# A change to a kernel

A Trainium2 kernel in raw Bass. Each change is traced through the code before it is run; then its result is given, and at the end why.

## The inputs

From the reference program:

~~~python
D_MODEL = 1024
BATCH = 1
SEQ = 256
DEPTH = 2
GRID_W = 64
HEAD_DIM = 128
ATTN_WIDTH = D_MODEL
N_HEADS = ATTN_WIDTH // HEAD_DIM
N_KV_HEADS = 2
GROUP = N_HEADS // N_KV_HEADS
KV_WIDTH = N_KV_HEADS * HEAD_DIM
Q_BLOCK = 128
ROPE_THETA = 10000.0
ROPE_HALF = HEAD_DIM // 2
POOL_WINDOWS = (2, 4, 8, 16)
N_POOL_GROUPS = 4
POOL_WIDTH = D_MODEL // 2
POOL_GROUP_DIM = POOL_WIDTH // N_POOL_GROUPS
IN_COLS = ATTN_WIDTH + 2 * KV_WIDTH + POOL_WIDTH + 2 * D_MODEL
N_PEER_HEADS = 8
PEER_QUERY_DIM = 512
SUBKEY_DIM = PEER_QUERY_DIM // 2
N_KEYS = 128
N_EXPERTS = N_KEYS * N_KEYS
PEER_TOPK = 16
TOKEN_BLOCK = 128
N_ADA = 6
EPS = 1e-6
CTX_LEN = 256
N_HEADS_2 = 16
HEAD_DIM_2 = D_MODEL // N_HEADS_2
D_FF = 2816
N_MIXERS = 2
NA_KH_MAX = 8
NA_KW = 16
NA_QC = 16
NA_KBW = 2 * NA_KW
CONV_W = 3
ROPE_BASE = 10000.0
N_MOD = 9
N_NA_LAYERS = (DEPTH + N_MIXERS - 1) // N_MIXERS
N_CONV_LAYERS = DEPTH // N_MIXERS
DN_ALPHA = (2.0 * DEPTH) ** 0.25
LN_EPS = 1e-6
def setup_inputs(seed=0):
    out = dict(first_inputs(seed))
    for name, value in second_inputs(seed + 1).items():
        if name != "x":
            out[name + "_2"] = value
    return out
def setup_inputs(seed=0):
    import zlib
    import numpy as np
    out = dict(_drawn_inputs(seed))
    spreads = {}
    factors = {'ada_b': 3.935,
     'norm_mix_w': 3.745,
     'q_norm_w': 8.0,
     'k_norm_w': 8.0,
     'pool_scale': 4.09,
     'norm_ffn_w': 2.795,
     'ctx_2': 200.0,
     'ada_b_2': 4.44,
     'na_rpb_2': 64.0,
     'c_ctx_2': 8.0}
    for name, (base, spread) in spreads.items():
        noise = np.random.default_rng([zlib.crc32(name.encode()), seed]).standard_normal(out[name].shape)
        drawn = base * np.exp(spread * noise) if base else spread * noise
        out[name] = jnp.asarray(drawn.astype(out[name].dtype))
    for name, factor in factors.items():
        out[name] = (out[name] * factor).astype(out[name].dtype)
    return out
~~~

## The kernel

This version passes the check below. Parts that the changes do not touch are left out, as marked.

~~~python
from collections import namedtuple
import numpy as np
import concourse.bass as bass
from concourse import mybir
from concourse.alu_op_type import AluOpType as ALU
F32 = mybir.dt.float32
F32R = mybir.dt.float32r
U32 = mybir.dt.uint32
ACT = mybir.ActivationFunctionType
AX = mybir.AxisListType
P = 128
D = 1024
KT = D // P
T = 256
TT = T // P
DEPTH = 2
GRID_W = 64
EPS = 1e-6
HEADS, KV_HEADS, HEAD_DIM = 8, 2, 128
# ... lines 20 to 22 left out
ROW_UNITS = 12
# ... lines 24 to 26 left out
HEADS2, HEAD_DIM2 = 16, 64
# ... lines 28 to 50 left out
        at = (8, 9, 11, 12, 13, 15, 16, 18, 20, 23, 25, 28, 30) if l == 0 else \
# ... lines 52 to 74 left out
def plan():
# ... lines 76 to 103 left out
    add("na_o", KT, True)
# ... lines 105 to 131 left out
    for name, units, split, source, groups in rows:
        before = ROW_UNITS if name.startswith("w_in") else 0
        out[name] = Stage(name, units, split, source, place[name, 0], s, r, g - before)
# ... lines 135 to 147 left out
def operands_made():
# ... lines 149 to 152 left out
    order += [(name, KT) for name in ("ffn.0.0", "ffn.0.0.x", "kv_ctx", "qkv", "na_o", "ffn.0.1", "ffn.1.0", "conv_in",
# ... lines 154 to 159 left out
BOUNDARIES = ("na_o", "ffn.0.1", "ffn.1.0", "conv_o", "ffn.1.1")
NORM_OF = {"na_o": (0, 1), "ffn.0.1": (0, 2), "ffn.1.0": (1, 0), "conv_o": (1, 1), "ffn.1.1": (1, 2)}
def column_places():
    at, out = 0, {}
# ... lines 164 to 167 left out
TABLES = [("ident", P), ("iota", P), ("cos1", T), ("sin1", T), ("inv_count", POOL_GROUPS * T),
          ("cos2", T), ("sin2", T), ("cos2_q", T), ("sin2_q", T), ("swap2", P), ("mask", GRID_W)]
def table_places():
    at, out = 0, {}
# ... lines 172 to 183 left out
        self.at = {}
    def __call__(self, name, k=1):
        self.at[name] = self.at.get(name, 0) + k
        return self.at[name]
def build(nc, ctx, stream, columns, tables, x_in, ctx_in, rpb, c_rows, norm_rows, head_rows, h_spill, c_spill, gate_spill, out):
    stages, order, place, spans, folded_units, fold_at, _ = plan()
    fold_after = folds_after()
    made = operands_made()
# ... lines 192 to 195 left out
    def sem(name):
        return ctx.enter_context(nc.semaphore(name))
    X = sb("X", [P, KT, T])
    XHL = sb("XHL", [P, KT, 2, T], F32R)
    XH, XL = XHL[:, :, 0, :], XHL[:, :, 1, :]
# ... lines 201 to 215 left out
    c_rows_at = side[:, 0:2 * D]
    c_query = side[:, 0:D].rearrange("p (n w) -> p n w", w=D // 2)
# ... lines 218 to 223 left out
    ident = sb("ident", [P, P])
# ... lines 225 to 230 left out
        at = 72 * DEPTH if side else 72 * l
# ... lines 232 to 236 left out
    c_kept = sb("c_kept", [P, 2, D // 2])
    small = sb("small", [P, 64])
    UNREAD = 62
    XT = X[:, :, :].rearrange("p k t -> p (k t)").rearrange("p (n w) -> p n w", w=D)
# ... lines 241 to 244 left out
    def stat(at, n=1):
        return small[:, at:at + n]
    TOTAL, LOCAL, SPREAD, APART, BETWEEN, MEAN, VARIANCE, DEVIATION, INVERSE, OFFSET = (0, 4, 8, 12, 14, 16, 18, 20, 22, 24)
    banks = [ctx.enter_context(nc.psum_tensor(f"bank{i}", [P, 512], F32)) for i in range(8)]
    def A(at, n):
        return arena[:, at:at + n]
    def tiles(at, n, w=T):
# ... lines 252 to 255 left out
        at = col_at[name][0]
# ... lines 257 to 266 left out
    QUERY, SCORES, REPL, CAND, CREPL, EQ, PICK = 0, 8192, 12288, 14336, 16384, 18432, 20480
    VALS, IDXU, IDXF = 22528, 22784, 23040
    TOPV, TOPU, TOPA, TOPB, TMPU = 23296, 23424, 23552, 23680, 24192
    CHOICES = 24320
    CANDIDATES = 4 * TOPK + 4 * (TOPK - 4)
    DECODE, DECODED = 25088, 25088 + 5 * P
    CTX, BIAS, X2, TAB2, RMS2 = 0, 2048, 10240, 14336, 16128
# ... lines 274 to 279 stand in the diff
    GATED, SQUARED = 12288, 14336
    X2HL = in_arena("X2HL", [P, KT, 2, T], X2, F32R)
    first_pair = (XH, XL, XHL[:, :, :, :].rearrange("p k two t -> p k (two t)"))
    second_pair = (X2HL[:, :, 0, :], X2HL[:, :, 1, :], X2HL[:, :, :, :].rearrange("p k two t -> p k (two t)"))
    pool_pair = (in_arena("pool_h", [P, POOL_GROUPS, T], POOLX, F32R)[:, :, :],
                 in_arena("pool_l", [P, POOL_GROUPS, T], POOLX + POOL_GROUPS * T, F32R)[:, :, :])
    merged_pair = (in_arena("merged_h", [P, KT, T], MERGED, F32R)[:, :, :],
# ... lines 287 to 293 left out
    def heads_of(at, tt, keys=False):
        first = at + tt * TOKEN_HEADS
        return A(first + D, KV_HEADS * HEAD_DIM) if keys else A(first, D)
# ... lines 297 to 305 left out
    c_experts = tiles(SUMS + D, 2, D // 2)
    unread_experts, unread_ffn = tiles(SUMS, 2, D // 2), tiles(QT, 2, D // 2)
    token_sums = tiles(SUMS, TT, D)
# ... lines 309 to 314 left out
    def norm_row(n, which, half):
        at = NORM_ROWS[n] + D * which + HALF * half
# ... lines 317 to 343 left out
    xh_ready = sem("xh_ready")
    xl_ready = sem("xl_ready")
# ... lines 346 to 349 left out
    dve_step = sem("dve_step")
# ... lines 351 to 358 left out
    roped = sem("roped")
    gates_sig = sem("gates_sig")
    scores_ready = sem("scores_ready")
    negmax_ready = sem("negmax_ready")
    exp_done = sem("exp_done")
    probs_ready = sem("probs_ready")
# ... lines 365 to 370 stand in the diff
    sum_turned = sem("sum_turned")
    route_scores = sem("route_scores")
    route_evacuated = sem("route_evacuated")
    top_shifted = sem("top_shifted")
    top_exp = sem("top_exp")
    choices_ready = sem("choices_ready")
# ... lines 377 to 433 left out
    def ctx_tile_at(j, late):
        k, rest = divmod(j - late - CTX_FROM, 3)
# ... lines 436 to 441 left out
    def _(sp):
# ... lines 443 to 455 left out
        sp.dma_start(c_kept[:, :, :], c_rows[0, :, :].rearrange("p (n w) -> p n w", w=D // 2)).then_inc(c_loaded, 16)
# ... lines 457 to 516 left out
    def _(pool):
        pool.dma_start(X[:, :, :], x_in).then_inc(x_loaded, 16)
        pool.dma_start(cols[:, :], columns).then_inc(prepared, 16)
        pool.dma_start(ident[:, :], tables[:, tab_at["ident"][0]:tab_at["ident"][0] + P]).then_inc(prepared, 16)
        pool.dma_start(iota[:, :], tables[:, tab_at["iota"][0]:tab_at["iota"][0] + P]).then_inc(prepared, 16)
        pool.memset(mean_d[:, :], 1.0 / D).then_inc(constants_set, 1)
# ... lines 523 to 526 left out
        for n in range(2):
            pool.dma_start(c_rows_at[:, n * D:(n + 1) * D], c_rows[1 + n, :, :]).then_inc(rows_loaded, 16)
        for l in range(DEPTH):
# ... lines 530 to 534 left out
            if l == 0:
                pool.wait_ge(c_ready, 2)
                for n in range(2):
                    pool.dma_start(c_spill[n, :, :], c_rows_at[:, n * D:(n + 1) * D]).then_inc(c_stored, 16)
                pool.wait_ge(c_stored, 32)
            else:
                pool.wait_ge(scores_ready, HEADS * l + 1)
                pool.dma_start(c_query, c_spill[0, :, :].rearrange("p (n w) -> p n w", w=D // 2))\
                    .then_inc(query_c_loaded, 16)
                pool.dma_start(c_experts, c_spill[0, :, :].rearrange("p (n w) -> p n w", w=D // 2))\
                    .then_inc(experts_c_loaded, 16)
                pool.wait_ge(folded, folds_by("fold1.1", 47))
                pool.dma_start(c_kept[:, :, :], c_spill[1, :, :].rearrange("p (n w) -> p n w", w=D // 2))\
# ... lines 548 to 554 left out
        for k in range(KT):
            if k >= 2:
                pool.wait_ge(xl_ready, made["ffn.0.0"] - KT + k - 1)
            pool.dma_start(HS[:, k % 2, :], ctx_in[:, k, :]).then_inc(ctx_staged[k % 2], 16)
        pool.wait_ge(xl_ready, made["ffn.0.0"])
        pool.wait_ge(gate_done, KEYS * DEPTH)
        pool.dma_start(c_ffn, c_spill[0, :, :].rearrange("p (n w) -> p n w", w=D // 2)).then_inc(ffn_c_loaded, 16)
# ... lines 562 to 564 left out
        for qb in range(TT):
            for r2 in range(2):
                row = 2 * qb + r2
                dst = arena[64 * r2:64 * r2 + 64, BIAS + qb * HEADS2 * T:BIAS + (qb + 1) * HEADS2 * T]
                pool.dma_start(dst.rearrange("p (h r) -> p h r", h=HEADS2),
# ... lines 570 to 572 left out
        for n, name in enumerate(("ffn.0.0.x", "qkv")):
            pool.wait_ge(xl_ready, made[name])
# ... lines 575 to 581 left out
        def load_gate(n, name=None, units=(0, 0)):
# ... lines 583 to 585 left out
            for part, k in enumerate(units):
# ... lines 587 to 589 left out
                pool.dma_start(A(GATE_SPREAD, D)[:, at], gate_spill[n:n + 1, at].broadcast_to([P, HALF]))\
                    .then_inc(gate_loaded, 16)
        def load_norm(n, name, units):
            for part, k in enumerate(units):
                beside(name, k)
                which, quarter = divmod(part, 4)
                at = slice(T * quarter, T * (quarter + 1))
                pool.dma_start(A(NORM_ROWS[n] + D * which, D)[:, at],
# ... lines 598 to 610 left out
    def _(act):
# ... lines 612 to 614 left out
        def hi(st, k, i=0, per=0):
            s, q = st.s + k, place[st.name, k]
            for half in range(2):
# ... lines 618 to 621 left out
                act.activation(wh[:, n % 4, :], raw[:, q % 4, HALF * half:HALF * (half + 1)],
                               ACT.Copy).then_inc(hi_ready, 1)
# ... lines 624 to 655 left out
        def second_part(at):
            def evacuate(k, bank, released):
                act.activation(arena[:, bass.ds(at + k * T, T)], bank[:, T:2 * T], ACT.Copy).then_inc(parts_copied, 1)
            return evacuate
        def to_arena(at, func=ACT.Copy, scale=1.0):
# ... lines 661 to 664 left out
        def pairs(st, nin, func, hooks=None, then=None, opened=False):
# ... lines 666 to 674 left out
            def second_parts(j):
# ... lines 676 to 680 left out
                act.activation(AG[:, j % 2, :], banks[4 + (st.g + j) % 2][:, T:2 * T], ACT.Copy).then_inc(parts_copied, 1)
                group_done(st, j * per if j else 1)
                act.activation(AP_[:, j % 2, :], banks[6 + (st.g + j) % 2][:, T:2 * T], ACT.Copy).then_inc(parts_copied, 1)
# ... lines 684 to 720 left out
        def operand(ks, source, shift=None, pair=first_pair):
            for k in ks:
                act.wait_ge(m_ready, seen("m_ready"))
                if shift is None:
                    act.activation(pair[0][:, k, :], source[:, k, :], ACT.Copy).then_inc(xh_ready, 1)
                else:
                    act.activation(pair[0][:, k, :], source[:, k, :], ACT.Identity, bias=shift(k)).then_inc(xh_ready, 1)
# ... lines 728 to 735 left out
        def take_table(func):
            act.activation(small[:, UNREAD:UNREAD + 1], eps[:, 0:1], func)
        def token_root(bank, func, dst, updates=0):
# ... lines 739 to 742 left out
        def copy_sum(st):
            for half in range(2):
                sum_closed(act, st, half)
                act.activation(token_sums[:, 0, HALF * half:HALF * (half + 1)], banks[half][:, :],
                               ACT.Copy).then_inc(sum_copied[0], 1)
# ... lines 748 to 754 left out
        for l in range(DEPTH):
# ... lines 756 to 781 left out
            def normed_heads(tt, heads):
                for h in heads:
                    source = banks[6 + tt][:, (h - HEADS) * P:(h - HEADS + 1) * P] if h >= HEADS else \
                        banks[2 * tt + h // 4][:, (h % 4) * P:(h % 4 + 1) * P]
                    act.activation(A(PROJ + tt * TOKEN_HEADS + h * P, P), source, ACT.Copy,
# ... lines 787 to 799 left out
            for tt in range(TT):
                square_heads(tt, banks[6 + tt], D, KV_HEADS * HEAD_DIM)
            for tt in range(TT):
                act.activation(A(VN, 2 * T).rearrange("p (g n w) -> p g n w", g=KV_HEADS, w=P)[:, :, tt, :],
                               banks[6 + tt][:, T:2 * T].rearrange("p (g w) -> p g w", w=P),
                               ACT.Copy).then_inc(first_values, 1)
# ... lines 806 to 820 left out
            for c in range(5):
                act.wait_ge(head_turned, 5 * l + c + 1)
                act.activation(A(ROPED + 512 * c, 512), banks[TURN_BANKS[c]][:, :], ACT.Copy).then_inc(roped, 1)
# ... lines 824 to 830 left out
            def exps(h):
# ... lines 832 to 834 left out
                for qb in range(TT):
                    if hh >= 2:
                        act.wait_ge(transposed, hh - 1)
                    act.activation(A(PR + (h % 2) * 512 + qb * T, T), banks[HEAD_BANKS[h % 4]][:, qb * T:(qb + 1) * T],
                                   ACT.Exp, bias=small[:, o + 2 + qb:o + 3 + qb], scale=softmax_scale,
                                   accum_out=small[:, o + 4 + qb:o + 5 + qb]).then_inc(exp_done, 1)
# ... lines 841 to 846 left out
            for h in range(HEADS):
                hh = l * HEADS + h
                act.wait_ge(transposed, hh + 1)
                if hh >= 2:
                    act.wait_ge(pv_done, hh - 1)
                act.activation(A(PT + (h % 2) * 512, 512), banks[6 + h % 2][:, :], ACT.Copy).then_inc(pt_copied, 1)
                if h + 2 < HEADS:
                    exps(h + 2)
                act.wait_ge(pv_done, hh + 1)
                act.activation(XH[:, h, :], banks[2 + h % 2][:, 0:T], ACT.Copy).then_inc(xh_ready, 1)
# ... lines 857 to 871 left out
            for c in range(4):
                if c == 3:
                    hi(U, 0)
                for tt in range(TT):
# ... lines 876 to 879 left out
                    act.activation(A(SCORES + tt * LISTS * KEYS + c * 512, 512), banks[6 + tt][:, :],
                                   ACT.Copy).then_inc(route_evacuated, 1)
            def row_highs(j, i=0):
# ... lines 883 to 885 left out
                act.activation(AH[:, j % 2, :], AP_[:, j % 2, :], ACT.Copy).then_inc(row_high, 1)
            first = l * BATCHES
            for u in range(KEYS):
# ... lines 889 to 893 left out
                for b in batches_of(u):
                    act.wait_ge(unweighted_ready, first + b + 1)
                    act.wait_ge(onehots_free, first + b + 1)
                    for n in range(BATCH):
                        t = BATCH * b + n
                        last = act.activation(by_weight[:, b % 2, n * P:(n + 1) * P], unweighted[:, n * P:(n + 1) * P],
                                              ACT.Copy, scale=routed[:, 2, t:t + 1])
# ... lines 901 to 905 left out
                for b in batches_of(u - 2):
# ... lines 907 to 909 left out
                    act.activation(A(b * HOT, HOT), banks[b % 2][:, :], ACT.Copy).then_inc(gate_banks_free, 1)
# ... lines 911 to 921 left out
            for j in range(2 + unrolled // 4 * 4, KEYS):
# ... lines 923 to 925 left out
                if k is not None:
                    act.wait_ge(m_ready, seen("m_ready"))
                    act.activation(XH[:, k, :], HS[:, k % 2, :], ACT.Copy).then_inc(xh_ready, 1)
# ... lines 929 to 932 left out
        ctx_tiles, modul, rms = tiles(CTX, KT), tiles(TMP, KT), A(RMS2, T)
# ... lines 934 to 940 left out
        def order_gate(n):
            act.wait_ge(gate_loaded, 32 * (n + 1))
            act.activation(A(GATE_ROW, D).rearrange("p (k w) -> p k w", w=P),
                           A(GATE_SPREAD, D).rearrange("p (w k) -> p k w", k=KT), ACT.Copy).then_inc(gate_ready, 1)
        def token_statistics(n):
# ... lines 946 to 950 left out
            act.activation(stat(DEVIATION, TT), stat(VARIANCE, TT), ACT.Sqrt, bias=eps[:, 0:1],
                           scale=1.0 / D).then_inc(deviation_ready, 1)
        def boundary(n):
            token_statistics(n)
            act.wait_ge(inverse_ready, n + 1)
            part = XT[:, 0, T:D]
            act.activation(part, part, ACT.Identity, bias=stat(OFFSET), scale=stat(INVERSE)).then_inc(normed_first, 1)
            def round_tile(k):
# ... lines 959 to 962 left out
                act.activation(XH[:, k, :], modul[:, k, :], ACT.Copy).then_inc(xh_ready, 1)
# ... lines 964 to 984 left out
        def values(st, tokens):
            group_done(st, st.units - 1)
            for tt in range(TT):
                for half in range(2):
                    act.activation(A(VNAT + (tokens + tt) * D + HALF * half, HALF), banks[2 * tt + half][:, :],
                                   ACT.Copy).then_inc(v_ready, 1)
# ... lines 991 to 1008 left out
        product(st, None, 16, 24, then=stages["na_o"])
        values(st, 0)
        before = DEPTH * HEADS
        def exps2(n):
            act.wait_ge(negmax_ready, before + n + 1)
            if n >= 2:
                act.wait_ge(transposed, before + 2 * (n - 2) + 2)
            o = 8 * (n % 4)
            for i in range(2):
                act.activation(A(PR2 + (n % 2) * 1024 + i * 512, 512), banks[PAIR_BANKS[n % 2] + i][:, :], ACT.Exp,
# ... lines 1019 to 1029 stand in the diff
                    act.wait_ge(pv_done, before + n - 1)
                act.activation(A(PT2 + (n % 2) * 1024 + i * 512, 512), banks[2 + i][:, :],
# ... lines 1032 to 1039 stand in the diff
        take_table(ACT.Sqrt)
        product(stages["na_o"], then=stages["ffn.0.1"], both=True)
        boundary(0)
        pairs(stages["ffn.0.1"], 2, ACT.Silu, {18: lambda: order_gate(1)}, then=stages["ffn.1.0"], opened=True)
        take_table(ACT.Sqrt)
        hi(stages["ffn.1.0"], 1)
        boundary(1)
        pairs(stages["ffn.1.0"], 2, ACT.Silu, {18: lambda: order_gate(2)}, then=stages["conv_in"], opened=True)
# ... lines 1048 to 1064 left out
    def _(dve):
        seen = Seen()
        steps = Steps()
        tt_op = dve.tensor_tensor
        MUL, ADD, SUB = ALU.mult, ALU.add, ALU.subtract
# ... lines 1070 to 1073 left out
        def lo(st, k, i=0, per=0):
            s, q = st.s + k, place[st.name, k]
            for half in range(2):
                n = 2 * s + half
                dve.wait_ge(hi_ready, n + 1 + 2 * per * i)
                tt_op(wl[:, n % 4, :], raw[:, q % 4, HALF * half:HALF * (half + 1)], wh[:, n % 4, :].bitcast(F32),
                      SUB).then_inc(lo_ready, 1)
            if (st.name, k) in fold_after:
                fold(st.name, *fold_after[st.name, k])
        def fold(host, name, n):
            q = place[name, n]
            if name == "fold2":
                l, at = divmod(n, 72)
# ... lines 1087 to 1095 left out
            unit = raw[:, q % 4, :].rearrange("p (n w) -> p n w", w=D // 2)
# ... lines 1097 to 1141 left out
        def pairs(st, nin, combine, hooks=None, then=None, opened=False):
# ... lines 1143 to 1159 left out
            def middle(j, i, body):
# ... lines 1161 to 1177 left out
                tt_op(AL[:, j % 2, :], AP_[:, j % 2, :], AH[:, j % 2, :].bitcast(F32), SUB).then_inc(act_ready, 1)
# ... lines 1179 to 1209 left out
        def rest(ks, source, shift=None, pair=first_pair):
            for k in ks:
                dve.wait_ge(xh_ready, seen("xh_ready"))
                high = pair[0][:, k, :].bitcast(F32)
                if shift is None:
                    tt_op(pair[1][:, k, :], source[:, k, :], high, SUB).then_inc(xl_ready, 1)
                else:
                    dve.scalar_tensor_tensor(pair[1][:, k, :], source[:, k, :], shift(k), high, ADD,
                                             SUB).then_inc(xl_ready, 1)
# ... lines 1219 to 1251 left out
        def stream_sum(st, factor, view, semaphore):
            for half in range(2):
                sum_closed(dve, st, half)
                dve.tensor_copy(token_sums[:, 1, HALF * half:HALF * (half + 1)], banks[2 + half][:, :])\
                   .then_inc(sum_copied[1], 1)
            for k in range(KT):
                if k % 2 == 0:
                    dve.wait_ge(sum_turned, seen("sum_turned"))
                dve.scalar_tensor_tensor(view[:, k, :], turned_sum(k), factor(k), view[:, k, :], MUL,
# ... lines 1261 to 1267 stand in the diff
            step(dve.tensor_scalar(coef[:, 0, :], modulation(l, base, 1, side), 1.0, None, ADD))
            settle()
            if bias is not None:
                step(tt_op(coef[:, 1, :], column(bias, 0, KT), coef[:, 0, :], MUL))
                settle()
                step(tt_op(coef[:, 1, :], coef[:, 1, :], modulation(l, base, 0, side), ADD))
# ... lines 1274 to 1281 left out
        for l in range(DEPTH):
# ... lines 1283 to 1436 left out
            tt_op(pm, pm, u, SUB).then_inc(pool_ready, 1)
# ... lines 1438 to 1448 left out
            def maxes(h):
# ... lines 1450 to 1452 left out
                step(dve.reduce_max(small[:, o:o + 2], banks[HEAD_BANKS[h % 4]][:, :].rearrange("p (q k) -> p q k", q=TT), AX.X))
                settle()
                dve.tensor_scalar(small[:, o + 2:o + 4], small[:, o:o + 2], -softmax_scale, None, MUL)\
                   .then_inc(negmax_ready, 1)
            def normalise(h):
                hh = l * HEADS + h
                o = (h % 4) * 8
                dve.wait_ge(exp_done, 2 * (hh + 1))
                step(dve.reciprocal(small[:, o + 6:o + 8], small[:, o + 4:o + 6]))
                settle()
                for qb in range(TT):
                    p = A(PR + (h % 2) * 512 + qb * T, T)
                    dve.tensor_scalar(p, p, small[:, o + 6 + qb:o + 7 + qb], None, MUL).then_inc(probs_ready, 1)
# ... lines 1466 to 1486 left out
            for h in range(HEADS):
# ... lines 1488 to 1491 left out
                dve.wait_ge(xh_ready, seen("xh_ready"))
                tt_op(XL[:, h, :], banks[2 + h % 2][:, 0:T], XH[:, h, :].bitcast(F32), SUB).then_inc(xl_ready, 1)
# ... lines 1494 to 1517 left out
            for tt in range(TT):
# ... lines 1519 to 1578 left out
                tt_op(tiles(RW, PEER_HEADS, TOPK), topv, topv[:, :, 0:1].broadcast_to([P, PEER_HEADS, TOPK]),
                      SUB).then_inc(top_shifted, 1)
# ... lines 1581 to 1619 left out
            for tt in range(TT):
                dve.wait_ge(top_exp, seen("top_exp"))
                w3 = tiles(CHOICES + 384 * tt + 256, PEER_HEADS, TOPK)
                step(dve.reduce_sum(small[:, 0:PEER_HEADS], w3, AX.X))
                settle()
                step(dve.reciprocal(small[:, 8:8 + PEER_HEADS], small[:, 0:PEER_HEADS]))
                settle()
                tt_op(w3, w3, small[:, 8:16].unsqueeze(2).broadcast_to([P, PEER_HEADS, TOPK]),
# ... lines 1628 to 1658 left out
            def row_lows(j, i=0):
# ... lines 1660 to 1662 left out
                tt_op(AL[:, j % 2, :], AP_[:, j % 2, :], AH[:, j % 2, :].bitcast(F32), SUB).then_inc(row_ready, 1)
# ... lines 1664 to 1684 left out
            for j in range(2 + unrolled // 4 * 4, KEYS):
# ... lines 1686 to 1696 left out
                if k is not None:
                    dve.wait_ge(xh_ready, seen("xh_ready"))
                    tt_op(XL[:, k, :], HS[:, k % 2, :], XH[:, k, :].bitcast(F32), SUB).then_inc(xl_ready, 1)
# ... lines 1700 to 1703 left out
        ctx_tiles, modul, rms = tiles(CTX, KT), tiles(TMP, KT), A(RMS2, T)
# ... lines 1705 to 1720 left out
        def centre(view, tile_wise=True):
            dve.wait_ge(stat_ready, seen("stat_ready"))
            for k in range(KT):
                tt_op(view[:, k, :], view[:, k, :], banks[6][:, 0:T], SUB).then_inc(centred, 1)
# ... lines 1725 to 1771 left out
        def masked(n):
            dve.wait_ge(bias_loaded, 16 * TT * 2)
            part = A(BIAS, TT * HEADS2 * T).rearrange("p (n c) -> p n c", c=GRID_W)[:, n * eighth:(n + 1) * eighth, :]
            step(tt_op(part, part, spread(mask, eighth), ADD))
        eighth = TT * HEADS2 * ROWS // 8
# ... lines 1777 to 1799 left out
        def rope2(at, cos, sin, c, n):
            x = tiles(at + 512 * c, 2)
            step(tt_op(tiles(TMP, 2), x, spread(cos, 2), MUL))
# ... lines 1803 to 1807 left out
            tt_op(x, x, tiles(TMP, 2), ADD).then_inc(roped, 1)
# ... lines 1809 to 1813 left out
        for c, (a, b) in enumerate(((18, 20), (20, 21), (21, 23), (23, 24))):
            rope2(KTL, cos2, sin2, c, 4 + c)
            update_view((4 + c,))
            product(st, None, a, b, then=stages["na_o"])
        before = DEPTH * HEADS
        def maxes2(n):
            t, qb = divmod(n, 2)
            o = 8 * (n % 4)
            for i in range(2):
                bank = banks[PAIR_BANKS[n % 2] + i]
                dve.wait_ge(scores_ready, before + 2 * n + i + 1)
                step(tt_op(bank[:, 0:T], bank[:, 0:T], A(BIAS + (qb * HEADS2 + 2 * t + i) * T, T), ADD))
            for i in range(2):
                dve.wait_ge(dve_step, steps.n - 1)
# ... lines 1828 to 1852 stand in the diff
            operand_coefficients(next_l, next_base, 0, f"ln_g.{l}.{which}", f"ln_b.{l}.{which}")
        def lo_half(st, k, half):
            n, q = 2 * (st.s + k) + half, place[st.name, k]
            dve.wait_ge(hi_ready, n + 1)
            tt_op(wl[:, n % 4, :], raw[:, q % 4, HALF * half:HALF * (half + 1)], wh[:, n % 4, :].bitcast(F32),
                  SUB).then_inc(lo_ready, 1)
        def token_sums_closed(st, n):
# ... lines 1860 to 1897 left out
            step(tt_op(stat(APART, TT), stat(LOCAL, TT), stat(LOCAL + TT, TT), SUB))
# ... lines 1899 to 1913 left out
        def boundary(st, n, then):
# ... lines 1915 to 1919 left out
            for tt, a, b in ((0, 0, T), (1, 0, T), (1, T, D)):
# ... lines 1921 to 1957 left out
        def ffn(name, l, which, n, then, after=None):
# ... lines 1959 to 1971 left out
        product(stages["na_o"], None, then=stages["ffn.0.1"])
        boundary(stages["na_o"], 0, stages["ffn.0.1"])
# ... lines 1974 to 2048 left out
    def _(pe):
# ... lines 2050 to 2059 left out
        def tile(st, k, i, per, out, pair):
            awaited = st.name in made and k == 0 and per == 0
            for half in range(2):
                n = 2 * (st.s + k) + half
                pe.wait_ge(lo_ready, n + 1 + 2 * per * i)
                for kk in range(4):
                    kt = 4 * half + kk
                    if awaited:
                        pe.wait_ge(xl_ready, made[st.name] - KT + kt + 1)
                    last = three(out, n, P * kk, P * (kk + 1), pair[0][:, kt, :], pair[1][:, kt, :], kt == 0,
                                 kt == KT - 1)
                last.then_inc(halves_free, 1)
        def merged_passes(out, n, a, b, pair, kt):
            high, both = pair[0][:, kt, :], pair[2][:, kt, :]
            if kt < KT - 1:
                pe.matmul(out, wh[:, n % 4, a:b], both, start=kt == 0, stop=False, skip_group_check=True)
# ... lines 2076 to 2085 left out
        def merged_opening(st, outs, pair):
            for half in range(2):
                pe.wait_ge(lo_ready, 2 * (st.s + 1) + half + 1)
                for kk in range(4):
                    kt = 4 * half + kk
                    pe.wait_ge(xl_ready, made[st.name] - KT + kt + 1)
                    for c in range(2):
                        last = merged_passes(outs[c], 2 * (st.s + c) + half, P * kk, P * (kk + 1), pair, kt)
                        if kk == 3 and (half or c == 0):
                            last.then_inc(halves_free, 1 + (half and c))
        def opening(st, outs, pair, shared):
            for half in range(2):
                pe.wait_ge(lo_ready, 2 * (st.s + 1) + half + 1)
                for kk in range(4):
                    kt = 4 * half + kk
                    pe.wait_ge(xl_ready, made[st.name] - KT + kt + 1)
                    for c in range(2):
                        last = three(outs[c], 2 * (st.s + c) + half, P * kk, P * (kk + 1), pair[0][:, kt, :],
                                     pair[1][:, kt, :], kt == 0 and not (shared and c), kt == KT - 1 and not
# ... lines 2105 to 2107 left out
        def product(st, a=0, b=None, pair=first_pair, opened=False, merged=False):
            b = st.units if b is None else b
            def one(k, i, per):
# ... lines 2111 to 2114 left out
                elif merged:
                    pe.wait_ge(xl_ready, made[st.name])
# ... lines 2117 to 2160 left out
        def query_rows(st):
            for k in range(KT):
                pe.wait_ge(xl_ready, made[st.name] - KT + k + 1)
# ... lines 2164 to 2172 left out
        def key_rows(st):
            for k in range(KT):
                n = 2 * (st.s + KT) + k
                pe.wait_ge(lo_ready, n + 1)
                for tt in range(TT):
                    out, at = banks[6 + tt][:, :], slice(tt * P, (tt + 1) * P)
                    pe.matmul(out, XH[:, k, at], wh[:, n % 4, :], start=k == 0, stop=False)
                    pe.matmul(out, XH[:, k, at], wl[:, n % 4, :], start=False, stop=False)
                    last = pe.matmul(out, XL[:, k, at], wh[:, n % 4, :], start=False, stop=k == KT - 1)
                last.then_inc(halves_free, 1)
        def value_rows(st, a, b, pair):
            for k in range(a, b):
                kt = k - (st.units - KT)
                for half in range(2):
                    n = 2 * (st.s + k) + half
                    pe.wait_ge(lo_ready, n + 1)
                    for tt in range(TT):
                        out, at = banks[2 * tt + half][:, :], slice(tt * P, (tt + 1) * P)
                        high, low = pair[0][:, kt, at], pair[1][:, kt, at]
                        pe.matmul(out, high, wh[:, n % 4, :], start=kt == 0, stop=False)
                        pe.matmul(out, high, wl[:, n % 4, :], start=False, stop=False)
                        last = pe.matmul(out, low, wh[:, n % 4, :], start=False, stop=kt == KT - 1)
# ... lines 2195 to 2242 left out
        def turn_sum():
            for half in range(2):
# ... lines 2245 to 2247 left out
                for o in range(4 * half, 4 * half + 4):
                    for tt in range(TT):
                        last = pe.transpose(turned_sum(o)[:, tt * P:(tt + 1) * P], token_sums[:, tt, o * P:(o + 1) * P],
                                            ident[:, :])
# ... lines 2252 to 2265 left out
        for l in range(DEPTH):
# ... lines 2267 to 2274 left out
            for c in range(5):
                for h in (2 * c, 2 * c + 1):
                    for tt in range(TT):
                        last = pe.transpose(banks[TURN_BANKS[c]][:, (h % 2) * T + tt * P:(h % 2) * T + (tt + 1) * P],
                                            A(ROT + tt * TOKEN_HEADS + h * P, P), ident[:, :])
# ... lines 2280 to 2290 left out
            def scores(h):
                for qb in range(TT):
                    last = pe.matmul(banks[HEAD_BANKS[h % 4]][:, qb * T:(qb + 1) * T], A(ROPED + h * T + qb * P, P),
                                     A(ROPED + (8 + h // 4) * T, T), start=True, stop=True)
                last.then_inc(scores_ready, 1)
            def begin_projection(kt):
                st = stages[f"attn_o.{l}"]
                n = 2 * st.s + kt // 4
                if kt == 0:
                    pe.wait_ge(exp_done, 2 * HEADS * l + 2 * (HEADS - 3))
                    pe.wait_ge(lo_ready, 2 * st.s + 2)
                for k in (kt, kt + 1):
                    pe.wait_ge(xl_ready, made[st.name] - HEADS + k + 1)
                    last = three(banks[4 + st.g % 2][:, 0:T], n, P * (k % 4), P * (k % 4 + 1), first_pair[0][:, k, :],
                                 first_pair[1][:, k, :], k == 0, k == KT - 1)
                if kt % 4 == 2:
                    last.then_inc(halves_free, 1)
            def turn_probs(h):
                hh = l * HEADS + h
                pe.wait_ge(probs_ready, 2 * (hh + 1))
                if h >= 2:
                    pe.wait_ge(pt_copied, hh - 1)
                for qb in range(TT):
                    for kt in range(TT):
                        last = pe.transpose(banks[6 + h % 2][:, kt * T + qb * P:kt * T + (qb + 1) * P],
                                            A(PR + (h % 2) * 512 + qb * T + kt * P, P), ident[:, :])
# ... lines 2317 to 2323 left out
            for k in range(POOL_GROUPS):
                pe.wait_ge(xl_ready, made[st.name] - POOL_GROUPS + k + 1)
# ... lines 2326 to 2329 left out
            for h in range(HEADS):
                hh = l * HEADS + h
                if h + 3 < HEADS:
                    if h:
                        pe.wait_ge(exp_done, 2 * hh)
# ... lines 2335 to 2340 left out
                if h >= 2:
                    pe.wait_ge(xl_ready, made[f"attn_o.{l}"] - HEADS + h - 1)
                else:
                    pe.wait_ge(pool_gated, 4 * l + 3 + h)
                for kt in range(TT):
                    last = pe.matmul(banks[2 + h % 2][:, 0:T], A(VN + (h // 4) * T + kt * P, P),
                                     A(PT + (h % 2) * 512 + kt * T, T), start=kt == 0, stop=kt == TT - 1)
                last.then_inc(pv_done, 1)
# ... lines 2349 to 2382 left out
            for u in range(KEYS):
# ... lines 2384 to 2387 left out
                if u == TURN_AT:
                    for tt in range(TT):
                        pe.wait_ge(choices_ready, seen("choices_ready"))
                        for n in range(3):
                            last = pe.transpose(banks[tt][:, n * P:(n + 1) * P], A(CHOICES + 384 * tt + n * P, P),
                                                ident[:, :])
# ... lines 2394 to 2448 left out
        before = DEPTH * HEADS
        def scores2(n):
            t, qb = divmod(n, 2)
            at = t * T
            for keys, k_at in enumerate((KTL, KTC)):
                for i in range(2):
                    part = slice(64 * i, 64 * i + 64)
                    if n >= 2 and keys == 0:
                        pe.wait_ge(exp_done, 2 * before + 2 * (n - 2) + i + 1)
                    last = pe.matmul(banks[PAIR_BANKS[n % 2] + i][:, keys * T:(keys + 1) * T],
                                     arena[part, QT + at + qb * P:QT + at + (qb + 1) * P],
                                     arena[part, k_at + at:k_at + at + T], start=True, stop=True)
                    if keys:
# ... lines 2462 to 2468 stand in the diff
                    last = pe.transpose(banks[2 + i][:, kt * P:(kt + 1) * P],
# ... lines 2470 to 2486 stand in the diff
        pe.wait_ge(roped, 5 * DEPTH + 8)
        pe.wait_ge(v_ready, 6)
        scores2(1)
        scores2(2)
        pe.wait_ge(v_ready, 8)
        turn_probs2(0)
        for n in range(HEADS2):
            if n + 3 < HEADS2:
                scores2(n + 3)
# ... lines 2496 to 2501 stand in the diff
                for half in range(2):
                    n = 2 * (st.s + k) + half
                    pe.wait_ge(lo_ready, n + 1)
                    for tt in range(TT):
                        out, at = banks[2 * tt + half][:, :], slice(tt * P, (tt + 1) * P)
                        high, low = XH[:, k, at], XL[:, k, at]
# ... lines 2508 to 2513 left out
        def boundary(n):
            pe.wait_ge(local_mean, len(CHUNKS) * n + 1)
            keep_busy(18, banks[4])
            for o in range(KT):
# ... lines 2518 to 2522 left out
                for tt in range(TT):
                    last = pe.transpose(turned_tile(n, o)[:, tt * P:(tt + 1) * P], XT[:, tt, o * P:(o + 1) * P],
                                        ident[:, :])
                if o % 2:
                    last.then_inc(pair_turned, 1)
        projection_rows(stages["na_o"], 0, KT - 1)
        pe.wait_ge(view_ready, 1 + 2 * KT)
        pe.wait_ge(xl_ready, made["na_o"])
        for tt in range(TT):
            for o in range(KT):
                last = pe.transpose(banks[4 + 2 * tt + o // 4][:, (o % 4) * P:(o % 4 + 1) * P],
                                    X[:, o, tt * P:(tt + 1) * P], ident[:, :])
        last.then_inc(base_turned, 1)
        projection_rows(stages["na_o"], KT - 1, KT)
# ... lines 2537 to 2550 left out
def shape_tables():
    at, n = table_places()
# ... lines 2553 to 2556 left out
    put("ident", np.eye(P, dtype=np.float32))
# ... lines 2558 to 2583 left out
    rope("2", HEAD_DIM2, 10000.0 ** (-np.arange(16) / 16))
    for name in ("cos2", "sin2"):
        a, w = at[name]
        put(name + "_q", out[:, a:a + w] * HEAD_DIM2 ** -0.5)
# ... lines 2588 to 2597 left out
def column_units(w):
    return w.reshape(D, -1, P).transpose(1, 2, 0)
def fill_stream(i):
# ... lines 2601 to 2603 left out
        at = stages[name].source
        stream[at:at + len(units)] = units
    for l in range(DEPTH):
        w, k_end = i["w_in"][l], HEADS * HEAD_DIM + 2 * KV_HEADS * HEAD_DIM
        put(f"w_in.{l}", np.concatenate([
            w[:, :D].reshape(KT, P, UNIT),
            w[:, D:k_end].reshape(KT // 2, 2, P, HALF).transpose(0, 2, 1, 3).reshape(KT // 2, P, UNIT),
# ... lines 2611 to 2634 left out
    at = stages["qkv"].source + 2 * KT
    stream[at:at + KT] = i["na_w_qkv_2"][0][:, 2 * D:].reshape(KT, P, UNIT)
    put("na_o", i["na_w_out_2"][0].reshape(KT, P, UNIT))
# ... lines 2638 to 2641 left out
    at, n = column_places()
# ... lines 2643 to 2663 left out
def skewed_bias(rpb):
    pad = GRID_W - NA_KW
    padded = np.zeros((HEADS2, RPB_H, RPB_W + 2 * pad), np.float32)
    padded[:, :, pad:pad + RPB_W] = rpb
    rows = [padded[:, :, GRID_W - 1 - qc:2 * GRID_W - 1 - qc] for qc in range(GRID_W)]
    return np.stack(rows).reshape(GRID_W, HEADS2, RPB_H * GRID_W)
def kernel(**inputs):
# ... lines 2671 to 2674 left out
    arrays = {
        "stream": fill_stream(i), "columns": fill_columns(i), "tables": shape_tables(),
        "x_t": transposed_tokens(i["x"]), "ctx_t": transposed_tokens(i["ctx_2"]), "rpb": skewed_bias(i["na_rpb_2"][0]),
        "c_rows": np.stack([np.tile(i[name].reshape(1, D), (P, 1)) for name in ("c", "c_2", "c_ctx_2")]),
# ... lines 2679 to 2684 left out
    out = nc.dram_tensor("out_t", (P, TT, D), F32, kind="ExternalOutput").ap()
    h_spill = nc.dram_tensor("h_spill", (KEYS, P, T), F32, kind="Internal").ap()
    c_spill = nc.dram_tensor("c_spill", (2, P, D), F32, kind="Internal").ap()
    gate_spill = nc.dram_tensor("gate_spill", (len(BOUNDARIES), D), F32, kind="Internal").ap()
# ... lines 2689 to 2692 left out
    return np.ascontiguousarray(y.transpose(1, 0, 2).reshape(T, D))[None]
~~~

## The check

Each version is built for the chip and then run in the instruction-level simulator with its race detector on. The run must end, and the outputs must be finite and agree with the reference within bounds. A version can fail by a data race, a semaphore race, a deadlock, NaN or inf, wrong values, a read of memory that it has not written, or a refusal by the build. The simulator fills memory that was never written with NaN and refuses most reads of bytes that still belong to an earlier tile.

## Change 1, to the kernel above

~~~diff
--- before.py
+++ after.py
@@ -274,6 +274,7 @@
     QT, KTL, KTC, TMP, VNAT = 16384, 18432, 22528, 26624, 28672
     ZSQ = VNAT
     PR2, PT2 = 10240, 12288
+    HEAD_TOKENS = TMP
     CONV, CU, CT = 16384, 2048, 4352
     GATE_ROW, GATE_SPREAD = 0, 1024
     NORM_ROWS = (22528, 24576, 28672, 30720, 6400)
@@ -365,6 +366,8 @@
     transposed = sem("transposed")
     pt_copied = sem("pt_copied")
     pv_done = sem("pv_done")
+    second_scaled = sem("second_scaled")
+    second_turned = sem("second_turned")
     pool_ready = sem("pool_ready")
     pool_gated = sem("pool_gated")
     sum_copied = [sem(f"sum_copied{i}") for i in range(TT)]
@@ -1019,11 +1022,13 @@
                                bias=small[:, o + 2 + i:o + 3 + i], scale=1.0,
                                accum_out=small[:, o + 4 + i:o + 5 + i]).then_inc(exp_done, 1)
         def head_pair_out(t):
-            act.wait_ge(pv_done, before + 2 * t + 2)
-            act.activation(XH[:, t, :], banks[6 + t % 2][:, 0:T], ACT.Copy).then_inc(xh_ready, 1)
+            act.wait_ge(second_turned, 2 * t + 2)
+            act.activation(XH[:, t, :], banks[7][:, 0:T], ACT.Copy).then_inc(xh_ready, 1)
         exps2(0)
         exps2(1)
         for n in range(HEADS2):
+            if n % 2 and n > 1:
+                head_pair_out(n // 2 - 1)
             for i in range(2):
                 act.wait_ge(transposed, before + 2 * n + i + 1)
                 if n >= 2:
@@ -1032,8 +1037,6 @@
                                ACT.Copy).then_inc(pt_copied, 1)
             if n + 2 < HEADS2:
                 exps2(n + 2)
-            if n % 2 == 0 and n:
-                head_pair_out(n // 2 - 1)
             if n == 9:
                 order_gate(0)
         head_pair_out(KT - 1)
@@ -1261,7 +1264,7 @@
                                          ADD).then_inc(semaphore, 1)
         def rest_of_head(k):
             dve.wait_ge(xh_ready, seen("xh_ready"))
-            tt_op(XL[:, k, :], banks[6 + k % 2][:, 0:T], XH[:, k, :].bitcast(F32), SUB).then_inc(xl_ready, 1)
+            tt_op(XL[:, k, :], banks[7][:, 0:T], XH[:, k, :].bitcast(F32), SUB).then_inc(xl_ready, 1)
         def modulation(l, base, n, side):
             return second_mod(l, base + 8 * n, base + 8 * (n + 1), side)
         def operand_coefficients(l, base, side, weight, bias=None):
@@ -1828,25 +1831,34 @@
                 step(dve.reduce_max(small[:, o + i:o + i + 1], banks[PAIR_BANKS[n % 2] + i][:, :], AX.X))
             settle()
             dve.tensor_scalar(small[:, o + 2:o + 4], small[:, o:o + 2], -1.0, None, MUL).then_inc(negmax_ready, 1)
-        def normalise2(n):
+        def inverse2(n):
             o = 8 * (n % 4)
             dve.wait_ge(exp_done, 2 * before + 2 * n + 2)
             step(dve.reciprocal(small[:, o + 6:o + 8], small[:, o + 4:o + 6]))
+        def scaled2(n):
+            o = 8 * (n % 4)
+            dve.wait_ge(pv_done, before + n + 1)
             settle()
+            if n >= 2:
+                dve.wait_ge(second_turned, n - 1)
             for i in range(2):
-                p = A(PR2 + (n % 2) * 1024 + i * 512, 512)
-                dve.tensor_scalar(p, p, small[:, o + 6 + i:o + 7 + i], None, MUL).then_inc(probs_ready, 1)
+                dve.tensor_scalar(A(HEAD_TOKENS + (n % 2) * P + i * HEAD_DIM2, HEAD_DIM2),
+                                  banks[6][:, i * HEAD_DIM2:(i + 1) * HEAD_DIM2], small[:, o + 6 + i:o + 7 + i], None,
+                                  MUL).then_inc(second_scaled, 1)
         maxes2(0)
         maxes2(1)
-        normalise2(0)
+        inverse2(0)
         maxes2(2)
         for n in range(HEADS2):
+            if n:
+                scaled2(n - 1)
             if n + 1 < HEADS2:
-                normalise2(n + 1)
+                inverse2(n + 1)
+            if n % 2 and n > 1:
+                rest_of_head(n // 2 - 1)
             if n + 3 < HEADS2:
                 maxes2(n + 3)
-            if n % 2 == 0 and n:
-                rest_of_head(n // 2 - 1)
+        scaled2(HEADS2 - 1)
         rest_of_head(KT - 1)
         add_bias(0, 2, 48, 72)
         def coefficients(l, which, next_l, next_base):
@@ -2462,7 +2474,7 @@
                         last.then_inc(scores_ready, 1)
         def turn_probs2(n):
             for i in range(2):
-                pe.wait_ge(probs_ready, 2 * before + 2 * n + i + 1)
+                pe.wait_ge(exp_done, 2 * before + 2 * n + i + 1)
                 if n:
                     pe.wait_ge(pt_copied, 2 * 8 + 2 * (n - 1) + i + 1)
                 for kt in range(4):
@@ -2470,17 +2482,24 @@
                                         A(PR2 + (n % 2) * 1024 + i * 512 + kt * P, P), ident[:, :])
                 last.then_inc(transposed, 1)
         def values2(n):
-            t, qb = divmod(n, 2)
-            if qb == 0 and t >= 2:
-                pe.wait_ge(xl_ready, made["na_o"] - KT + t - 1)
+            t = n // 2
+            if n:
+                pe.wait_ge(second_scaled, 2 * n)
             for i in range(2):
                 pe.wait_ge(pt_copied, 2 * 8 + 2 * n + i + 1)
-            for kt in range(4):
-                for i in range(2):
-                    last = pe.matmul(banks[6 + t % 2][64 * i:64 * i + 64, qb * P:(qb + 1) * P],
-                                     A(VNAT + kt * D + (2 * t + i) * HEAD_DIM2, HEAD_DIM2),
-                                     A(PT2 + (n % 2) * 1024 + i * 512 + kt * P, P), start=kt == 0, stop=kt == 3)
+            for i in range(2):
+                for kt in range(4):
+                    last = pe.matmul(banks[6][:, i * HEAD_DIM2:(i + 1) * HEAD_DIM2],
+                                     A(PT2 + (n % 2) * 1024 + i * 512 + kt * P, P),
+                                     A(VNAT + kt * D + (2 * t + i) * HEAD_DIM2, HEAD_DIM2), start=kt == 0, stop=kt == 3)
             last.then_inc(pv_done, 1)
+        def turn_head(n):
+            t, qb = divmod(n, 2)
+            pe.wait_ge(second_scaled, 2 * n + 2)
+            if qb == 0 and t:
+                pe.wait_ge(xl_ready, made["na_o"] - KT + t)
+            pe.transpose(banks[7][:, qb * P:(qb + 1) * P], A(HEAD_TOKENS + (n % 2) * P, P),
+                         ident[:, :]).then_inc(second_turned, 1)
         pe.wait_ge(roped, 5 * DEPTH + 5)
         scores2(0)
         value_rows(stages["qkv"], 23, 24, second_pair)
@@ -2496,6 +2515,9 @@
             if n + 1 < HEADS2:
                 turn_probs2(n + 1)
             values2(n)
+            if n:
+                turn_head(n - 1)
+        turn_head(HEADS2 - 1)
         def projection_rows(st, a, b):
             for k in range(a, b):
                 pe.wait_ge(xl_ready, made[st.name] - KT + k + 1)
~~~

### Trace

1. Hunks in order.
- `HEAD_TOKENS = TMP`: arena floats 26624 to 26879, two slots of 128.
- New semaphores `second_scaled`, `second_turned`.
- ACT `head_pair_out`: waits `second_turned`, reads `banks[7]`, moves to the head of odd trips.
- DVE `rest_of_head`: reads `banks[7]`.
- DVE `normalise2` splits into `inverse2` (reciprocal into `small`) and `scaled2` (`banks[6]` times the reciprocal into HEAD_TOKENS); the `probs_ready` increments go.
- PE `turn_probs2` waits `exp_done`; `values2` swaps operands and writes `banks[6][:, 0:128]`; new `turn_head` transposes into `banks[7]`.

2. Numbers: `before` = 16. `scaled2(n)` raises `second_scaled` to 2n+2, `turn_head(n)` raises `second_turned` to n+1, `values2(n)` raises `pv_done` to 17+n, `exps2(n)` raises `exp_done` to 32+2n+2.

3. Shapes and operands. `values2`: lhsT is PT2, [128 keys, 128 queries]; rhs is VNAT, [128 keys, 64]; out is [128 queries, 64], fp32. `scaled2` has one PSUM input and a per-query pointer scalar in SBUF. The transpose of [128 queries, 128 dims] gives [dims, queries] at columns qb·128, the layout `XH[:, t, :]` had. All legal, and scaling after the product is the same mathematics.

4. Do the two groups in bank 6 spoil each other? The loop is now `for i` outside `for kt`, so group 0 closes before group 1 starts. The Trainium skill, "PSUM — Partial Sum Buffer", states that a first matmul clears the bits of the bank, not the data. Group 0's sum survives.

5. Bank 6 reuse. `values2(n)` waits `second_scaled >= 2n`, both reads of `scaled2(n-1)`; `scaled2(n)` waits `pv_done >= before + n + 1`. n=1: 2 and 18; n=15: 30 and 32. Both directions are ordered.

6. HEAD_TOKENS. `turn_head(n)` waits `second_scaled >= 2n+2`; `scaled2(n)` waits `second_turned >= n-1`, which is `turn_head(n-2)`, the last reader of slot n%2. The earlier user is `rope2`'s `tiles(TMP, 2)`, whose last read raises `roped`; PE waits `roped >= 18` before `scores2(1)` and so before `values2(0)`. The later user `modul` is written after `na_o`, behind all `xl_ready` counts. Closed.

7. Bank 7. `turn_head(2t)` waits `xl_ready >= made - 8 + t`, the count of `rest_of_head(t-1)`, which follows `xh_ready` of `head_pair_out(t-1)`. ACT reads after `second_turned >= 2t+2`, both halves. t=1: `turn_head(2)` follows the readers of pair 0; t=7: ACT waits 16, reached by the final `turn_head(15)`. The later transposes into banks 4 to 7 wait `xl_ready >= made["na_o"]`, so that reuse holds too.

8. PR2. `exps2(n)` overwrites slot n%2 after `transposed` of n-2; `turn_probs2(n)` reads after `exp_done >= 32+2n+i+1`. DVE no longer touches PR2. The dropped `probs_ready` increments are awaited by no printed line after the first model's layers.

9. Is there a cycle? PE trip n: `scores2(n+3)`, `turn_probs2(n+1)`, `values2(n)`, `turn_head(n-1)`. DVE trip n: `scaled2(n-1)`, `inverse2(n+1)`, `rest_of_head`, `maxes2(n+3)`. ACT trip n: `head_pair_out`, copies of n, `exps2(n+2)`.
- Trip 3: `head_pair_out(0)` needs `turn_head(1)` of PE trip 2, which needs `scaled2(1)` of DVE trip 2, after `values2(1)`. `turn_head(2)` in PE trip 3 needs `rest_of_head(0)` of DVE trip 3, behind `inverse2(4)`, which needs `exps2(4)` of ACT trip 2, which needs `maxes2(4)` of DVE trip 1 and `scores2(4)` of PE trip 1.
- `scores2(n+3)` needs `exps2(n+1)`, ACT trip n-1. `exps2(n+2)` needs `maxes2(n+2)`, DVE trip n-1.
Every wait points to an earlier position; no cycle forms.

10. Reciprocal read after write. `small[o+6:o+8]` is written by `step(reciprocal)` in `inverse2(n)` and read in `scaled2(n)`, which calls `settle()` first. The body of `settle` is left out; its printed uses pair it with the preceding `step`. The wait covers all steps so far, so this read is ordered.

11. Reciprocal slot overwrite. `scaled2(n)` reads columns o+6, o+7 with o = 8·(n%4); `inverse2(n+4)` rewrites them. DVE order: `scaled2(n)` opens trip n+1, `inverse2(n+4)` is in trip n+3. Is there a completion chain? `scaled2(n+2)`, earlier in trip n+3, waits `second_turned >= n+1`, `turn_head(n)`, which waited `second_scaled >= 2n+2`. That closes it.

12. The sums `small[o+4:o+6]`. `inverse2(n)` reads them in trip n-1; `exps2(n+4)` rewrites them after `negmax_ready` of `maxes2(n+4)`, whose `settle()` follows the reciprocal's step. Closed. `inverse2(0)` then `maxes2(2)`: different columns (6, 7 against 16 to 19).

13. The wait `dve.wait_ge(dve_step, steps.n - 1)` in `maxes2`: the two adds are the last steps; i=0 waits for the first add, and after the reduce is stepped, i=1 waits for the second. An unsettled reciprocal step before them only shifts the count, which `steps.n` tracks. Are the `dve_step` increments in order? The Trainium skill, "PSUM — Partial Sum Buffer", gives VectorE a strict FIFO queue. The count is met by one increment.

14. The negated maxima, `small[o+2:o+4]`. `exps2(n)` reads them as bias; `maxes2(n+4)` in DVE trip n+1 rewrites them, after `inverse2(n+2)` waited `exp_done` of `exps2(n+2)`. Ordered.

15. Are XH and XL free when written? `head_pair_out(t)` now waits for `turn_head(2t+1)`, which is behind `values2(2t+1)`, so the earlier ordering is implied.

16. Semaphore waits. `second_scaled` has only DVE increments, `second_turned` only PE increments, each attached to the producing instruction. PE's wait on `exp_done` counts ACT increments only. PT2 slot reuse keeps `pv_done >= before + n - 1`. The first writes to banks 6 and 7 follow `roped >= 18` and `v_ready >= 8`; the first write to bank 7 now comes earlier in step count than `values2(2)` did, yet after `values2(1)`. The earlier readers of bank 7 are in lines left out.

17. Range. Exponentials are at most 1 and each sum is at least 1, so the unnormalised product over 512 keys stays finite, even with the context scaled by 200; fp32 rounding is comparable.

18. Weighing. No printed line leaves an access unordered, no cycle appears, and the values agree in layout. The riskiest new access is the transpose into `banks[7]` against the ACT and DVE readers of the previous pair, closed by `pe.wait_ge(xl_ready, made["na_o"] - KT + t)`; next is the overwrite of `banks[6]`, closed by `pe.wait_ge(second_scaled, 2 * n)`. The remaining risk is a race with a user of bank 7 or TMP in unprinted lines. The forecast is a pass.

Verdict before the run: it passes the check (chance of passing: 80 in 100).

### Result

The version passed the check.

## Why change 1 passed

A near version failed with a data race:

~~~text
PsumBankConflict: PSUM bank conflict (core 0): DVE READ(bank6) and the earlier PE WRITE(bank6) both use PSUM bank 6, partitions 0-31, and nothing orders them: the earlier instruction is PE instruction #16930 and engine DVE is only synchronized with PE instructions through #16914.
Prior Instruction I-34160 :  PE Matmult out=[dt.float32@bank6_set+448:[[512, 128], [1, 64]]] in=[dt.float32@arena_set+31808:[[32768, 128], [1, 64]], dt.float32@arena_set+14208:[[32768, 128], [1, 128]]] start_tensor_calc=False stop_tensor_calc=True tile_size=(128, 128) tile_position=(0, 0)  update:S[pv_done]++1
[cut]
~~~

From that version to this one (the hunks that bear on the fault; 5 others are left out):

~~~diff
--- before.py
+++ after.py
@@ -1844,7 +1843,6 @@
                 dve.wait_ge(second_turned, n - 1)
             for i in range(2):
-                at = T + qb * P + i * HEAD_DIM2
                 dve.tensor_scalar(A(HEAD_TOKENS + (n % 2) * P + i * HEAD_DIM2, HEAD_DIM2),
-                                  banks[6 + t % 2][:, at:at + HEAD_DIM2], small[:, o + 6 + i:o + 7 + i], None,
+                                  banks[6][:, i * HEAD_DIM2:(i + 1) * HEAD_DIM2], small[:, o + 6 + i:o + 7 + i], None,
                                   MUL).then_inc(second_scaled, 1)
         maxes2(0)
@@ -1853,12 +1851,12 @@
         maxes2(2)
         for n in range(HEADS2):
+            if n:
+                scaled2(n - 1)
             if n + 1 < HEADS2:
                 inverse2(n + 1)
+            if n % 2 and n > 1:
+                rest_of_head(n // 2 - 1)
             if n + 3 < HEADS2:
                 maxes2(n + 3)
-            if n:
-                scaled2(n - 1)
-            if n % 2 and n > 1:
-                rest_of_head(n // 2 - 1)
         scaled2(HEADS2 - 1)
         rest_of_head(KT - 1)
@@ -2485,13 +2483,12 @@
                 last.then_inc(transposed, 1)
         def values2(n):
-            t, qb = divmod(n, 2)
-            if qb == 0 and t >= 2:
-                pe.wait_ge(xl_ready, made["na_o"] - KT + t - 1)
+            t = n // 2
+            if n:
+                pe.wait_ge(second_scaled, 2 * n)
             for i in range(2):
                 pe.wait_ge(pt_copied, 2 * 8 + 2 * n + i + 1)
             for i in range(2):
-                at = T + qb * P + i * HEAD_DIM2
                 for kt in range(4):
-                    last = pe.matmul(banks[6 + t % 2][:, at:at + HEAD_DIM2],
+                    last = pe.matmul(banks[6][:, i * HEAD_DIM2:(i + 1) * HEAD_DIM2],
                                      A(PT2 + (n % 2) * 1024 + i * 512 + kt * P, P),
                                      A(VNAT + kt * D + (2 * t + i) * HEAD_DIM2, HEAD_DIM2), start=kt == 0, stop=kt == 3)
~~~

The exposed place is PSUM bank 6, where PE writes `values2(n)` and DVE reads it in `scaled2`. The deciding rule comes from the Trainium skill, "PSUM — Partial Sum Buffer": two engines in one bank and quadrant collide even on disjoint columns, so the guard goes by bank. The message applies the same rule.

The message pins the near version's writer. Column 448 is 256 + 128 + 64, 31808 is `VNAT` + 3·1024 + 64, and 14208 is `PT2` + 1024 + 512 + 384: the last matmul of `values2(1)`. That matmul writes columns 448 to 511, and `values2(1)` as a whole writes columns 384 to 511. The reader is likely `scaled2(0)`, on columns 256 to 383. It stood behind `maxes2(4)`, so DVE knew PE only up to `scores2(4)`. Eight transposes and eight matmuls follow, which matches the 16 between #16914 and #16930. The only reader-side wait in `values2` was `if qb == 0 and t >= 2`, not taken at n = 1.

The passing version has the same reader and writer in bank 6, but `pe.wait_ge(second_scaled, 2 * n)` holds `values2(n)` until both reads of `scaled2(n - 1)` complete, and `dve.wait_ge(pv_done, before + n + 1)` orders the other direction. A run on the chip: not run.

The trace in hindsight. Step 5 decided it: both directions on bank 6 are ordered, with counts 2 and 18 at n = 1, and 30 and 32 at n = 15. Step 18 ranked bank 7 first, while the near run broke on bank 6, its second choice. Step 10 guessed the left-out body of `settle`, and steps 12 and 13 lean on the same left-out helpers. Steps 6, 8 and 16 rested on unprinted users of `TMP`, `probs_ready` and bank 7. The result settles these doubts for the simulator's race detector only.

To carry over. When a change adds an engine that reads a PSUM bank between matmul groups, check that the next matmul into that bank waits for the read to complete, even where the columns are disjoint.
